# A change to a kernel

A Trainium2 kernel in raw Bass. Each change is traced through the code before it is run; then its result is given, and at the end why.

## The inputs

From the reference program:

~~~python
D_MODEL = 1024
BATCH = 1
SEQ = 256
DEPTH = 2
N_META = 16
BLOCK = 128
PAD = BLOCK - N_META
ROPE_THETA = 10000.0
NORM_EPS = 1e-6
MASK_VALUE = -1e30
MLA_HEADS = 8
MLA_Q_LORA = 256
MLA_KV_LORA = 128
MLA_NOPE = 64
MLA_ROPE = 32
MLA_V = 64
MLA_QK = MLA_NOPE + MLA_ROPE
SB_HEADS = 8
SB_HEAD_DIM = 64
DIFF_HEADS = 4
DIFF_HEAD_DIM = 64
DIFF_V_DIM = 2 * DIFF_HEAD_DIM
N_BRANCHES = 3
MLA_OUT = MLA_HEADS * MLA_V
SB_OUT = SB_HEADS * SB_HEAD_DIM
DIFF_QK = DIFF_HEADS * 2 * DIFF_HEAD_DIM
DIFF_OUT = DIFF_HEADS * DIFF_V_DIM
BRANCH_WIDTH = MLA_OUT + SB_OUT + DIFF_OUT
D_FF = 4 * D_MODEL
IN_SIZES = (MLA_Q_LORA, MLA_KV_LORA, MLA_ROPE,
            SB_OUT, SB_OUT, SB_OUT,
            DIFF_QK, DIFF_QK, DIFF_OUT,
            N_BRANCHES * D_MODEL)
IN_COLS = sum(IN_SIZES)
MOBA_HEAD_DIM = 128
MOBA_HEADS = D_MODEL // (2 * MOBA_HEAD_DIM)
MOBA_BLOCK = 256
MOBA_TOPK = 3
MOBA_QBLOCK = 32
GLA_DV = 128
GLA_HEADS = D_MODEL // (2 * GLA_DV)
GLA_DK = GLA_DV // 2
def setup_inputs(seed=0):
    out = dict(first_inputs(seed))
    for name, value in second_inputs(seed + 1).items():
        if name != "x":
            out[name + "_2"] = value
    return out
def setup_inputs(seed=0):
    import zlib
    import numpy as np
    out = dict(_drawn_inputs(seed))
    spreads = {}
    factors = {'mla_cq_norm_g': 8.0,
     'mla_ckv_norm_g': 6.136,
     'mla_q_norm_g': 8.0,
     'mla_k_norm_g': 7.693,
     'diff_q_norm_g': 3.447,
     'diff_k_norm_g': 3.57,
     'diff_out_norm_g': 3.11,
     'gate_b': 6.011,
     'rpe_bias_2': 10.772,
     'ev_gk_b_2': 8.0,
     'ev_norm_2': 27.923,
     'od_a_log_2': 3.989,
     'od_norm_2': 34.313}
    for name, (base, spread) in spreads.items():
        noise = np.random.default_rng([zlib.crc32(name.encode()), seed]).standard_normal(out[name].shape)
        drawn = base * np.exp(spread * noise) if base else spread * noise
        out[name] = __import__('jax').numpy.asarray(drawn.astype(out[name].dtype))
    for name, factor in factors.items():
        out[name] = (out[name] * factor).astype(out[name].dtype)
    return out
~~~

## The kernel

This version passes the check below. Parts that the changes do not touch are left out, as marked.

~~~python
import math
from contextlib import contextmanager
import numpy as np
import concourse.bass as bass
from concourse import mybir
F32 = mybir.dt.float32
ALU = mybir.AluOpType
ACT = mybir.ActivationFunctionType
AX = mybir.AxisListType.X
P = 128
D = 1024
DC = D // P
SEQ = 256
META = 16
T = META + SEQ
DEPTH = 2
# ... lines 17 to 19 left out
TILES = [(0, META), (META, P), (META + P, P)]
# ... lines 21 to 26 left out
NE, TOPK, NG = 64, 6, 8
ROUTED_SCALE = 2.5
ALPHA = float((2 * DEPTH) ** 0.25)
CH = 64
WSLOT = 2048
BIG = 1e30
# ... lines 33 to 38 stand in the diff
    large = exact + (np.log(d / exact) / math.log(2048 / exact) * 16).astype(np.int32)
    return np.where(dist < exact, dist, np.minimum(large, 31))
# ... lines 41 to 47 left out
def shape_constants():
# ... lines 49 to 82 left out
    oh = np.zeros((P, 512))
    j = np.arange(SEQ)
# ... lines 85 to 91 stand in the diff
    at, out = 0, {}
    for n, w in parts:
        out[n] = (at, w)
        at += w
    return out, at
# ... lines 97 to 103 stand in the diff
         ("ln_ffn_b_2", 16), ("ev_gk_b_2", 2), ("ev_norm_2", 1), ("od_conv_w_2", 96), ("od_norm_2", 1), ("c_2", 8)]
COL_AT, COL_N = columns_of(COL_W)
# ... lines 106 to 112 left out
    for L in range(DEPTH):
# ... lines 114 to 134 left out
class Done:
    def __init__(self, nc, name, known):
        self.sem, self.n, self.known = nc.alloc_semaphore(name), 0, known.get(name, {})
        self.at, self.turns, self.loop = {}, {}, None
    def up(self, instruction, *what):
        instruction.then_inc(self.sem, 1)
        self.n += 1
        if what:
            self.at[what] = self.n
        return self.n
    def mark(self, *what):
        self.at[what] = self.n
    def of(self, *what):
        return self.known.get(what, 1)
# ... lines 149 to 151 left out
        what, i = self.loop
        return self.n + self.turns_of(*what) * i
    def turns_of(self, *what):
        return self.known.get(("turns",) + what, 1)
class Ring:
# ... lines 157 to 160 left out
    def landed(self, n):
        return self.ready[n % self.depth], 16 * (n // self.depth + 1)
def advance(steps, n):
    for _ in range(n):
        next(steps, None)
def run(steps):
    for _ in steps:
        pass
# ... lines 169 to 171 left out
def build(nc, io, out_ap, known):
    te, ve, ac, po, sp = nc.tensor, nc.vector, nc.scalar, nc.gpsimd, nc.sync
    sb = nc.alloc_sbuf_tensor
    PS = nc.alloc_psum_tensor("PS", [P, 8, 512], F32)
    CST, COLS, ROWS = sb("CST", [P, CONST_N], F32), sb("COLS", [P, COL_N], F32), sb("ROWS", [P, ROW_N], F32)
    RTR, GKW, RPE = sb("RTR", [P, DEPTH, DC, NE], F32), sb("GKW", [16, 256], F32), sb("RPE", [32, 4], F32)
    NTI = sb("NTI", [P, DEPTH], mybir.dt.int32)
    EIDI = sb("EIDI", [P, DEPTH, 4 + NOV], mybir.dt.int32)
    LAM = sb("LAM", [P, 8], F32)
    X, H = sb("X", [P, DC, T], F32), sb("H", [P, DC, T], F32)
    MODS = sb("MODS", [P, 6 + DEPTH * 48], F32)
    MOD = MODS[:, 6:].rearrange("p (l c) -> p l c", l=DEPTH)
# ... lines 184 to 196 stand in the diff
    stored = nc.alloc_semaphore("stored")
    EPOCHS = DEPTH + 1
    PES = [Done(nc, f"pe_done{e}", known) for e in range(EPOCHS)]
    VES = [Done(nc, f"ve_done{e}", known) for e in range(EPOCHS)]
    ACS = [Done(nc, f"ac_done{e}", known) for e in range(EPOCHS)]
    POS = Done(nc, "po_done", known)
# ... lines 203 to 215 left out
    def cst(name, parts=P):
        a, w = CONST_AT[name]
        return CST[0:parts, a:a + w]
# ... lines 219 to 227 left out
    S = SEQ
# ... lines 229 to 248 left out
    def gates(c, n=1):
# ... lines 250 to 269 left out
    E_LG, E_BC, E_KE, E_QE, E_KN = [area(14080 + 512 * j, 2, S) for j in range(5)]
# ... lines 271 to 287 left out
    class At:
        def __init__(self):
            self.at = 0
        def get(self, *dims):
            self.at += int(np.prod(dims))
            return area(self.at - int(np.prod(dims)), *dims)
    ar = At()
# ... lines 295 to 306 stand in the diff
    B_GU, B_X, B_D = 4, 5, (6, 7)
    def weights(L, e):
        return [io["experts"][L, e, which] for which in range(3)]
    def weights_at(L, e):
        return [io["experts"][L, bass.ds(e, 1), which].rearrange("o p w -> (o p) w") for which in range(3)]
    @contextmanager
    def repeat(engine, done, n, *what):
        before = done.n
        with engine.Fori(0, n) as i:
            done.loop = what, i
            yield i
            done.loop = None
        done.turns[what] = done.n - before
        if isinstance(n, int):
            done.n = before + n * done.turns[what]
    def tensor_program():
        PE, VE, AC = PES[0], VES[0], ACS[0]
        owed, turn, held = [[] for _ in range(8)], [0], []
# ... lines 325 to 327 left out
        def mm(out, lhsT, rhs, start=True, stop=True):
            return te.matmul(out, lhsT, rhs, start=start, stop=stop, skip_group_check=True)
        def transposed(out, src):
            n = src.shape[0]
            return te.matmul(out, src, ident[0:n, 0:n], start=True, stop=True, is_transpose=True, skip_group_check=True)
        def bank(what, *readers):
# ... lines 334 to 337 left out
            for done, label in owed[b]:
                te.wait_ge(done.sem, done.of(*label))
# ... lines 340 to 348 left out
        def used(n=None):
            dense_at[uses[0] - 1 if n is None else n] = (PES.index(PE), PE.n)
        def sum_k(out, lhs, rhs, more=True):
# ... lines 352 to 357 left out
        def feature_steps(what, src, kc, width, n_slots, readers):
            for s in range(n_slots):
                n, slot = uses[0], take(kc, 256)
                for j in range(2):
                    label = what + (2 * s + j,)
# ... lines 363 to 368 left out
        def token_steps(what, src, kc, tiles, n_slots, readers, step=256):
            for s in range(n_slots):
                use, slot = uses[0], take(kc, step)
                for t, (t0, n) in enumerate(tiles):
                    label = what + (s, t)
# ... lines 374 to 691 left out
        def odd_mixer():
# ... lines 693 to 708 left out
            def by_head(what, t, lhs, rhs, readers):
                for q in range(2):
                    label = (what, t, q)
# ... lines 712 to 790 left out
        def moe_layer(L):
            ring = experts[L]
            n = [0]
            def expert(k, w):
                n[0] += 1
                te.wait_ge(*ring.landed(n[0] - 1))
# ... lines 797 to 817 left out
            for bk in (4, 5):
                for done, label in owed[bk]:
                    te.wait_ge(done.sem, done.of(*label))
# ... lines 821 to 824 left out
                PE.up(m, "shared gate up", L, bk)
            for b in range(8):
# ... lines 827 to 832 stand in the diff
                for t in range(2):
                    m = sum_k(PS[:, 2 * t + q, :], [M_EX[:, 1, k, t * P:(t + 1) * P] for k in range(2)],
                              [slot[:, k, 512 * q:512 * q + 512] for k in range(2)])
# ... lines 836 to 844 stand in the diff
                    w = [slots(2 * g + e, DC, 256) for e in range(2)]
# ... lines 846 to 850 left out
            def down(slots, what):
                w = [slots(e, 2, D) for e in range(2)]
                for q in range(2):
                    for f in range(2):
                        for e in range(2):
# ... lines 856 to 872 stand in the diff
                    te.wait_ge(*ring.landed(first + j))
                    return ring.slot(first + j, k, w)
                return of
            def landed_in(first, i):
                def of(j, k, w):
                    sem, count = ring.landed(first + j)
# ... lines 879 to 920 stand in the diff
        def moe_end(L):
# ... lines 922 to 928 stand in the diff
                    for e in range(2):
                        m = mm(PS[e * CAP:(e + 1) * CAP, B_D[q], :], M_HB[:, f, e * CAP:(e + 1) * CAP],
                               w[e][:, f, 512 * q:512 * q + 512], start=f == 0, stop=f == 1)
                PE.up(m, "last down", L, q)
            for q in range(2):
                te.wait_ge(VE.sem, VE.of("last ye", L, q))
                for t in range(2):
                    m = mm(PS[:, 2 * t + q, :], M_PWT[:, t, :], M_YE[:, q, :], start=False, stop=False)
                PE.up(m, "summed", L, q)
            for b in range(8):
                owed[b] = []
            te.wait_ge(VE.sem, VE.of("y", L, 0))
            te.wait_ge(AC.sem, AC.of("y", L, 1))
            te.wait_ge(VE.sem, VE.of("y", L, 2))
            te.wait_ge(AC.sem, AC.of("y", L, 3))
            for c in range(DC):
                o = bank(("yt", L, c), VE)
                for t in range(2):
                    m = transposed(o[:, t * P:(t + 1) * P], M_Y[:, t, c * P:(c + 1) * P])
                PE.up(m, "yt", L, c)
            layer_norm(("ffn ln", L))
        te.wait_ge(first_loads, 64)
        te.wait_ge(VE.sem, VE.of("acc zeroed"))
        for L in range(DEPTH):
            first_layer(L)
        te.wait_ge(VE.sem, VE.of("ff2 ends", DEPTH - 1))
        ada_sum(PS[:, 0, 0:6], ("last ada sums",))
        te.wait_ge(VE.sem, VE.of("modulations"))
        te.wait_ge(later_loads, 64)
        even_mixer()
        moe_layer(0)
        PE, VE, AC = PES[1], VES[1], ACS[1]
        moe_end(0)
        odd_mixer()
        moe_layer(1)
        PE, VE, AC = PES[2], VES[2], ACS[2]
        moe_end(1)
    def vector_program():
        PE, VE, AC = PES[0], VES[0], ACS[0]
        def own():
            ve.wait_ge(VE.sem, VE.so_far())
# ... lines 970 to 987 left out
        def norm_rope(what, TMt, gain, d, nope, cos, sin, work, L):
# ... lines 989 to 999 left out
            x1, x2 = TMt[:, :, :, nope:nope + hf], TMt[:, :, :, nope + hf:d]
# ... lines 1001 to 1032 left out
        def ada_chunks(s, turn):
            sem, count = ada_landed[s], turn
# ... lines 1035 to 1169 left out
                ve.wait_ge(AC.sem, AC.of("gates", L, br))
# ... lines 1171 to 1482 left out
        def moe_layer(L):
# ... lines 1484 to 1527 left out
            own()
            VE.up(ve.tensor_tensor(M_WT, M_WT, sm.broadcast_to([P, 2, NE]), ALU.mult))
# ... lines 1530 to 1536 stand in the diff
            own()
# ... lines 1538 to 1543 stand in the diff
                VE.up(ve.tensor_scalar(M_FROM, M_CNT, float(q * CAP), None, ALU.is_gt))
                own()
                VE.up(ve.tensor_tensor(M_XE, M_XE, M_FROM, ALU.add))
# ... lines 1547 to 1549 left out
            VE.up(ve.tensor_scalar(M_EVEN, cst("entry")[:, 0:NOV:2], M_FROM[:, NE - 1:NE], None, ALU.is_lt))
# ... lines 1551 to 1553 left out
            VE.up(ve.tensor_scalar(M_NT[:, 1:2], M_NT[:, 0:1], 1.0, None, ALU.add))
            own()
# ... lines 1556 to 1565 stand in the diff
            ve.wait_ge(AC.sem, AC.of("shared sigmoid", L))
            VE.up(ve.tensor_tensor(ex, ex, gp, ALU.mult))
# ... lines 1568 to 1610 stand in the diff
                VE.up(ve.tensor_tensor(M_HM, M_HM, PS[:, B_GU, 256:512], ALU.mult), *what, "hidden")
                if before:
# ... lines 1613 to 1633 stand in the diff
            ve.wait_ge(PE.sem, PE.of("summed", L, 1))
            for t in range(2):
                VE.up(ve.tensor_copy(M_Y[:, t, 0:512], PS[:, 2 * t, :]), "y", L, 2 * t)
            for c in range(DC):
                VE.up(ve.tensor_scalar(X2[:, c, :], X2[:, c, :], ALPHA, None, ALU.mult))
            own()
            for c in range(DC):
                ve.wait_ge(PE.sem, PE.of("yt", L, c))
                VE.up(ve.scalar_tensor_tensor(X2[:, c, :], ps("yt", L, c)[:, 0:S], MOD[:, L, 40 + c:41 + c], X2[:, c, :], ALU.mult, ALU.add),
                      "yt", L, c)
            own()
            layer_norm(("ffn ln", L), lambda c: col("ln_ffn_g_2", 8 * L + c), lambda c: col("ln_ffn_b_2", 8 * L + c))
# ... lines 1646 to 1655 left out
        for L in range(DEPTH):
            first_layer(L)
        ve.wait_ge(PE.sem, PE.of("last ada sums"))
        VE.up(ada_out(PS[:, 0, 0:6], slice(96, 102)))
        own()
        for L in range(DEPTH):
# ... lines 1662 to 1666 left out
        own()
# ... lines 1668 to 1680 stand in the diff
        Copy, Exp, Ln, Square, Abs, Sigmoid = ACT.Copy, ACT.Exp, ACT.Ln, ACT.Square, ACT.Abs, ACT.Sigmoid
        def own():
            if AC.n:
                ac.wait_ge(AC.sem, AC.so_far())
        def act(dst, src, f, bias=0.0, scale=1.0):
            return ac.activation(dst, src, f, bias=bias, scale=scale)
# ... lines 1687 to 1689 left out
        def inverse_root(what, sums, width, n):
            ac.wait_ge(PE.sem, PE.of(*sums))
# ... lines 1692 to 1709 left out
        def norm_rope(what, TMt, d, work, L, between=iter(())):
# ... lines 1711 to 1804 left out
                    ac.wait_ge(VE.sem, VE.of("sb", L, h))
# ... lines 1806 to 1810 left out
                    ac.wait_ge(VE.sem, VE.of("sb", L, h, "logits"))
# ... lines 1812 to 1846 left out
            ac.wait_ge(PE.sem, PE.of(what, "sums"))
            AC.up(act(ST[:, 0:S], ps(what, "sums")[:, 0:S], Copy, scale=1.0 / D), what, "mean")
# ... lines 1849 to 1868 left out
        def even_mixer():
# ... lines 1870 to 1892 left out
            def gla():
# ... lines 1894 to 1902 left out
                last = E_BC.rearrange("p a (n c) -> p a n c", c=CH)[:, :, :, CH - 1]
# ... lines 1904 to 1982 left out
        def moe_layer(L):
            ac.wait_ge(PE.sem, PE.of("router", L))
            AC.up(act(M_SC, ps("router", L)[:, 0:2 * NE].rearrange("p (t e) -> p t e", t=2), Sigmoid), "router", L)
            for t in range(2):
# ... lines 1987 to 2012 stand in the diff
            turns = ac.value_load(NTI[0:1, L:L + 1], min_val=1, max_val=1 + NOV // 2)
            with repeat(ac, AC, turns, "more", L) as i:
                pair(("more", L), lambda done, label: done.of(*label) + done.turns_of("more", L) * i)
            ac.wait_ge(PE.sem, PE.of("before more", L) + PE.turns_of("more", L) * turns)
            ac.wait_ge(VE.sem, VE.of("before more", L) + VE.turns_of("more", L) * turns)
        def moe_end(L):
            ac.wait_ge(PE.sem, PE.of("summed", L, 1))
            for t in range(2):
                AC.up(act(M_Y[:, t, 512:1024], PS[:, 2 * t + 1, :], Copy), "y", L, 2 * t + 1)
            ac.preload_act_table_set("natural_log_exp_and_others")
            layer_norm(("ffn ln", L))
        cut = CONST_AT["mb_add"][0]
        ac.dma_start(X[:], io["xT"]).then_inc(first_loads, 16)
        ac.dma_start(COLS[:], io["cols"]).then_inc(first_loads, 16)
# ... lines 2027 to 2037 left out
        for L in range(DEPTH):
# ... lines 2039 to 2042 left out
        PE, VE, AC = PES[1], VES[1], ACS[1]
# ... lines 2044 to 2046 left out
        PE, VE, AC = PES[2], VES[2], ACS[2]
# ... lines 2048 to 2051 left out
    def gpsimd_program():
        PE, VE, AC = PES[0], VES[0], ACS[0]
        for L in range(DEPTH):
            if L:
                po.wait_ge(VE.sem, VE.of("ff2 ends", L - 1))
            POS.up(po.memset(QTM, 0.0))
            POS.up(po.memset(KTM, 0.0), "mla zeroed", L)
            po.wait_ge(PE.sem, PE.of("mla", L, MLA_H - 1, "out"))
            po.wait_ge(VE.sem, VE.of("attended a", L))
            POS.up(po.memset(DQ, 0.0))
            POS.up(po.memset(DK, 0.0), "diff zeroed", L)
        po.wait_ge(VE.sem, VE.of("even rb", 2))
        po.wait_ge(AC.sem, AC.of("even rb", 3))
        po.dma_start(skew, E_RB).then_inc(skew_stored, 16)
        po.wait_ge(skew_stored, 16)
        for h in range(4):
# ... lines 2068 to 2073 stand in the diff
            for n in range(loads[0], loads[0] + count):
                if n >= dense.depth:
                    epoch, use = dense_at.get(n - dense.depth, (0, 1))
                    sp.wait_ge(PES[epoch].sem, use)
                rows, columns = DENSE[n][3], DENSE[n][5]
                size = rows // P * columns
                sp.dma_start(WD[:, n % dense.depth, 0:size], io["dense"][n, :, 0:size]).then_inc(dense.ready[n % dense.depth], 16)
            loads[0] += count
        def ada_load(L, i, first):
            for s in range(ADA):
                sp.dma_start(WM[:, s], io["ada"][L, 3 * (first + i) + s]).then_inc(ada_landed[s], 16)
        def first_layer(L):
            VE = VES[0]
            load(38)
            for i in range(4):
                load(4)
                if i == 0:
                    sp.wait_ge(VE.sem, VE.of("h2", L))
                else:
                    sp.wait_ge(VE.sem, VE.of("ff1 ada", L) + VE.turns_of("ff1", L) * (i - 1))
                ada_load(L, i, 0)
            for i in range(4):
                load(4)
                if i == 0:
                    sp.wait_ge(VE.sem, VE.of("ff1 ends", L))
                else:
                    sp.wait_ge(VE.sem, VE.of("ff2 ada", L) + VE.turns_of("ff2", L) * (i - 1))
# ... lines 2101 to 2105 left out
        def moe_layer(L):
            PE, VE = PES[L], VES[L]
            ring = experts[L]
            def fill(n, src):
                sem, _ = ring.landed(n)
                sp.dma_start(WM[:, n % ring.depth], src).then_inc(sem, 16)
            def used(label, count=0):
                sp.wait_ge(PE.sem, PE.of(*label) + count)
# ... lines 2114 to 2120 left out
            fill(6, e[1][1])
            used(("shared gate up", L, 5))
# ... lines 2123 to 2132 stand in the diff
                after(("gu", 0))
                fill(n, of(0, 0))
                fill(n + 1, of(0, 1))
                after(("gu", 1))
                fill(n + 2, of(1, 0))
                fill(n + 3, of(1, 1))
# ... lines 2139 to 2150 stand in the diff
                return sp.value_load(EIDI[0:1, L, bass.ds(at, 1)], min_val=0, max_val=NE - 1)
# ... lines 2152 to 2162 stand in the diff
        even_mixer()
        sp.wait_ge(VES[0].sem, VES[0].of("modulations"))
        moe_layer(0)
        odd_mixer()
        sp.wait_ge(PES[1].sem, PES[1].of("kv", 1, 1))
        sp.wait_ge(VES[1].sem, VES[1].of("kv", 1, 1, 1))
        moe_layer(1)
        sp.wait_ge(stored, 16)
# ... lines 2171 to 2175 left out
    counts = {done.sem.name: {**done.at, **{("turns",) + what: n for what, n in done.turns.items()}}
# ... lines 2177 to 2181 left out
def kernel(**inputs):
    import concourse.bacc as bacc
    from concourse.bass_utils import run_bass_kernel_spmd
    get = {k: np.asarray(v) for k, v in inputs.items()}
# ... lines 2186 to 2190 left out
    tokens = np.concatenate([get["meta_tokens"], get["x"][0]], 0)
# ... lines 2192 to 2205 left out
    _, known = program({})
    nc, _ = program(known)
# ... lines 2208 to 2210 left out
~~~

## The check

Each version is built for the chip and then run in the instruction-level simulator with its race detector on. The run must end, and the outputs must be finite and agree with the reference within bounds. A version can fail by a data race, a semaphore race, a deadlock, NaN or inf, wrong values, a read of memory that it has not written, or a refusal by the build. The simulator fills memory that was never written with NaN and refuses most reads of bytes that still belong to an earlier tile.

## Change 1, to the kernel above

~~~diff
--- before.py
+++ after.py
@@ -33,6 +33,8 @@
 CAP = 64
 NOV = SEQ * TOPK // (CAP + 1) + 1
 NENT = NE + NOV
+STATIC = 6
+OUTSIDE = 512
 def rpe_bucket(dist):
     exact = 16
     d = np.maximum(dist, 1).astype(np.float32)
@@ -85,7 +87,8 @@
     oh[rpe_bucket(SEQ - 1 - j), j] = 1
     c["bucket_rev"] = oh
     c["before"] = i[:, None] < i[None]
-    c["iota64"] = np.broadcast_to(np.arange(CAP)[None], (P, CAP))
+    c["iota"] = np.broadcast_to(np.arange(SEQ)[None], (P, SEQ))
+    c["token"] = np.arange(P)[:, None] + np.array([[0, P]]) - OUTSIDE
     c["entry"] = np.broadcast_to(np.arange(NOV)[None], (P, NOV))
     return {n: np.asarray(v, np.float32) for n, v in c.items()}
 def columns_of(parts):
@@ -97,7 +100,7 @@
 CONST_W = [("ident", P), ("ones", P), ("causal_add", SW), ("strict_neg", SW), ("strict_add", SW), ("scan_keep", SW),
            ("mla_cos", 48), ("mla_sin", 48), ("df_cos", 96), ("df_sin", 96), ("mb_add", 384), ("cum", P),
            ("chunk_ones", P), ("strictT", P), ("levelT", 6 * P), ("gla_causalT", CH), ("gla_keep", SEQ),
-           ("bucket_rev", 512), ("before", P), ("iota64", CAP), ("entry", NOV)]
+           ("bucket_rev", 512), ("before", P), ("iota", SEQ), ("token", 2), ("entry", NOV)]
 CONST_AT, CONST_N = columns_of(CONST_W)
 COL_W = [("ln1_g", 16), ("mla_cq_norm_g", 4), ("mla_ckv_norm_g", 2), ("diff_out_norm_g", 2), ("gate_b", 48),
          ("ln2_g", 16), ("ada_b_2", 96), ("ln_mix_g_2", 16), ("ln_mix_b_2", 16), ("ln_ffn_g_2", 16),
@@ -184,13 +187,13 @@
     CA = sb("CA", [P, DC], F32)
     ST = sb("ST", [P, 512], F32)
     EPSC = sb("EPSC", [P, 4], F32)
-    ARENA_N = 19800
+    ARENA_N = 19608
     AR = sb("AR", [P, ARENA_N], F32)
     WD, WM = sb("wdense", [P, 4, WSLOT], F32), sb("wmoe", [P, 6, WSLOT], F32)
     first_loads, later_loads = nc.alloc_semaphore("first_loads"), nc.alloc_semaphore("later_loads")
     dense = Ring(WD, 4, [nc.alloc_semaphore(f"dense_landed{s}") for s in range(4)])
     experts = [Ring(WM, 6, [nc.alloc_semaphore(f"expert_landed{s}_{L}") for s in range(6)]) for L in range(DEPTH)]
-    tails = [[nc.alloc_semaphore(f"tail_landed{s}_{L}") for s in range(2)] for L in range(DEPTH)]
+    tails = [[nc.alloc_semaphore(f"tail_landed{s}_{L}") for s in (1, 2)] for L in range(DEPTH)]
     ADA = 3
     ada_landed = [nc.alloc_semaphore(f"ada_landed{s}") for s in range(ADA)]
     skew_stored, skew_loaded = nc.alloc_semaphore("skew_stored"), nc.alloc_semaphore("skew_loaded")
@@ -295,12 +298,17 @@
     M_SC, M_SE, M_WT = ar.get(2, NE), ar.get(2, 72), ar.get(2, NE)
     M_G8, M_GS, M_GM = ar.get(2, 8, 8), ar.get(2, 12), ar.get(2, 8)
     M_M8, M_RP, M_Y = ar.get(2, 8), ar.get(2, 72), ar.get(2, D)
-    M_RK, M_WA = ar.get(2, NENT + 4), ar.get(2, NENT + 4)
+    M_RK, M_WA = ar.get(2, NENT + 4), ar.get(2, NENT // 2 + 2, 3)
     M_SEL, M_CNT, M_XE = ar.get(2, NE), ar.get(NE), ar.get(NE)
     M_FROM, M_ONES = ar.get(NE), ar.get(NE)
     M_NT, M_EVEN = ar.get(2), ar.get(NOV // 2)
-    M_HT, M_EX, M_XG = ar.get(2, D), ar.get(2, 2, S), ar.get(DC, P)
-    M_PM, M_PW, M_PWT = ar.get(2, 2, CAP), ar.get(2, 2, CAP), ar.get(2, P)
+    M_HT, M_EX, M_XG, M_XT = ar.get(2, D), ar.get(2, 2, S), ar.get(DC, P), ar.get(D)
+    M_PM, M_PWT, M_IW = ar.get(2, 2, CAP), ar.get(2, P), ar.get(NENT // 2 + 2, 3)
+    M_IX = sb("IX", [P, 2], mybir.dt.uint32)
+    M_NUM = ar.get(SEQ)
+    tokens = [nc.dram_tensor(f"tokens{L}", (SEQ, D), F32, kind="Internal").ap() for L in range(DEPTH)]
+    tokens_stored = [nc.alloc_semaphore(f"tokens_stored{L}") for L in range(DEPTH)]
+    tokens_landed = [nc.alloc_semaphore(f"tokens_landed{L}") for L in range(DEPTH)]
     M_HB, M_YE, M_HM = ar.get(2, P), ar.get(2, 512), ar.get(256)
     M_MEM, M_ENT = ar.get(NOV, NE), ar.get(NOV)
     M_T1, M_FP, M_RP1, M_EID = ar.get(NOV, NE), ar.get(NE), ar.get(2, NE), ar.get(4 + NOV)
@@ -827,6 +835,12 @@
                 for done, label in owed[b]:
                     te.wait_ge(done.sem, done.of(*label))
                 owed[b] = []
+            def numbers(p, *label):
+                for t in range(2):
+                    m = mm(PS[:, B_D[1], 0:3], M_PM[:, t], M_WA[:, t, bass.ds(p, 1), :], start=t == 0, stop=t == 1)
+                PE.up(m, *label)
+            te.wait_ge(VE.sem, VE.of("chosen 0", L))
+            numbers(0, "numbers 0", L)
             te.wait_ge(VE.sem, VE.of("shared hidden", L))
             slot = expert(2, D)
             for q in range(2):
@@ -836,9 +850,7 @@
             PE.up(m, "shared down", L)
             def gather(half, what):
                 for c in range(4):
-                    o = PS[:, B_X, c * P:(c + 1) * P]
-                    mm(o, M_HT[:, 0, (4 * half + c) * P:(4 * half + c + 1) * P], M_PM[:, 0], start=True, stop=False)
-                    m = mm(o, M_HT[:, 1, (4 * half + c) * P:(4 * half + c + 1) * P], M_PM[:, 1], start=False, stop=True)
+                    m = transposed(PS[:, B_X, c * P:(c + 1) * P], M_XT[:, (4 * half + c) * P:(4 * half + c + 1) * P])
                 PE.up(m, *what)
             def gate_up(slots, what):
                 for g in range(2):
@@ -856,17 +868,13 @@
                             m = mm(PS[e * CAP:(e + 1) * CAP, B_D[q], :], M_HB[:, f, e * CAP:(e + 1) * CAP],
                                    w[e][:, f, 512 * q:512 * q + 512], start=f == 0, stop=f == 1)
                     PE.up(m, *what, q)
-            def add_up(q):
+            def add_up(q, what):
                 for t in range(2):
                     m = mm(PS[:, 2 * t + q, :], M_PWT[:, t, :], M_YE[:, q, :], start=False, stop=False)
-                return m
+                PE.up(m, *what, q)
             def turn_hidden(what):
                 for f in range(2):
                     m = transposed(PS[:, B_D[0], f * P:(f + 1) * P], M_HM[:, f * P:(f + 1) * P])
-                PE.up(m, *what)
-            def turn_weights(what):
-                for t in range(2):
-                    m = transposed(PS[:, B_D[1], t * P:(t + 1) * P], M_PW[:, t].rearrange("p e s -> p (e s)"))
                 PE.up(m, *what)
             def landed(first):
                 def of(j, k, w):
@@ -879,42 +887,46 @@
                     te.wait_ge(sem, count + 16 * i)
                     return ring.slot(first + j, k, w)
                 return of
-            def pair(what, slots, before, at):
-                PE.mark(*what, "gathered before")
+            def pair(what, p, slots, landings, before, at):
+                PE.at[what + ("added before",)] = PE.n - 1
                 te.wait_ge(AC.sem, at(AC, what + ("x1 read before",)))
                 gate_up(lambda j, k, w: slots(j, k, w), what + ("gu",))
                 if before:
                     te.wait_ge(AC.sem, at(AC, what + ("turned before",)))
                     down(lambda j, k, w: slots(4 + j, k, w), what + ("d",))
-                te.wait_ge(VE.sem, at(VE, what + ("chosen",)))
+                te.wait_ge(tokens_landed[L], landings)
                 gather(0, what + ("x0",))
                 if before:
                     te.wait_ge(VE.sem, at(VE, what + ("ye", 0)))
-                    add_up(0)
+                    add_up(0, what + ("added",))
                 te.wait_ge(AC.sem, at(AC, what + ("x0",)))
                 gather(1, what + ("x1",))
+                te.wait_ge(VE.sem, at(VE, what + ("chosen",)))
                 if before:
                     te.wait_ge(VE.sem, at(VE, what + ("ye", 1)))
-                    add_up(1)
+                numbers(p + 2, *what, "numbers")
+                if before:
+                    add_up(1, what + ("added",))
                 te.wait_ge(VE.sem, at(VE, what + ("hidden",)))
                 turn_hidden(what + ("hb",))
-                te.wait_ge(VE.sem, at(VE, what + ("pw",)))
-                turn_weights(what + ("pwt",))
-            te.wait_ge(VE.sem, VE.of("first chosen", L))
-            te.wait_ge(VE.sem, VE.of("shared hidden", L))
+            te.wait_ge(VE.sem, VE.of("chosen 1", L))
+            numbers(1, "numbers 1", L)
+            te.wait_ge(tokens_landed[L], 16)
             gather(0, ("first x0", L))
             te.wait_ge(AC.sem, AC.of("first x0", L))
             gather(1, ("first x1", L))
             static = lambda done, label: done.of(*label)
-            pair(("pair0", L), landed(3), False, static)
-            pair(("pair1", L), landed(7), True, static)
-            with repeat(te, PE, NE // 2 - 3, "pairs", L) as i:
-                pair(("pairs", L), landed_in(13, i), True,
+            pair(("pair", L, 0), 0, landed(3), 32, False, static)
+            for p in range(1, STATIC):
+                pair(("pair", L, p), p, landed(7 + 6 * (p - 1)), 16 * (p + 2), True, static)
+            n0 = 7 + 6 * (STATIC - 1)
+            with repeat(te, PE, NE // 2 - 1 - STATIC, "pairs", L) as i:
+                pair(("pairs", L), i + STATIC, landed_in(n0, i), 16 * (STATIC + 2) + 16 * i, True,
                      lambda done, label: done.of(*label) + done.turns_of("pairs", L) * i)
             PE.mark("before more", L)
             turns = te.value_load(NTI[0:1, L:L + 1], min_val=1, max_val=1 + NOV // 2)
             with repeat(te, PE, turns, "more", L) as i:
-                pair(("more", L), landed_in(13 + 6 * (NE // 2 - 3), i), True,
+                pair(("more", L), i + (NE // 2 - 1), landed_in(n0 + 6 * (NE // 2 - 1 - STATIC), i), 16 * (NE // 2 + 1) + 16 * i, True,
                      lambda done, label: done.of(*label) + done.turns_of("more", L) * i)
             te.wait_ge(VE.sem, VE.of("before more", L) + VE.turns_of("more", L) * turns)
             te.wait_ge(AC.sem, AC.of("before more", L) + AC.turns_of("more", L) * turns)
@@ -922,7 +934,8 @@
             ring = tails[L]
             def slots(j, k, w):
                 te.wait_ge(ring[j], 16)
-                return WM[:, j, 0:k * w].rearrange("p (k w) -> p k w", k=k)
+                return WM[:, 1 + j, 0:k * w].rearrange("p (k w) -> p k w", k=k)
+            te.wait_ge(VE.sem, VE.of("last weights", L))
             w = [slots(e, 2, D) for e in range(2)]
             for q in range(2):
                 for f in range(2):
@@ -1530,7 +1543,9 @@
             VE.up(ve.memset(M_RK, -1.0))
             VE.up(ve.memset(M_WA, 0.0))
             own()
-            VE.up(ve.tensor_copy(M_WA[:, :, 0:NE], M_WT))
+            for t in range(2):
+                VE.up(ve.tensor_copy(M_WA[:, t, 0:NE // 2, 1:3], M_WT[:, t].rearrange("p (a b) -> p a b", b=2)))
+                VE.up(ve.tensor_copy(M_WA[:, t, :, 0], cst("token")[:, t:t + 1].broadcast_to([P, NENT // 2 + 2])))
             ve.wait_ge(PE.sem, PE.of("ranks", L))
             rk = M_RK[:, :, 0:NE]
             VE.up(ve.scalar_tensor_tensor(rk, ps("ranks", L)[:, 0:2 * NE].rearrange("p (t e) -> p t e", t=2), 1.0, M_SEL, ALU.add, ALU.mult))
@@ -1538,6 +1553,7 @@
             VE.up(ve.tensor_scalar(rk, rk, -1.0, None, ALU.add))
             VE.up(ve.tensor_copy(M_CNT, ps("ranks", L)[:, 2 * NE:3 * NE]), "ranks", L)
             VE.up(ve.memset(M_ONES, 1.0))
+            VE.up(ve.tensor_scalar(M_NUM, cst("iota"), -float(OUTSIDE), None, ALU.add))
             own()
             VE.up(ve.tensor_scalar(M_XE, M_CNT, float(CAP), None, ALU.is_gt))
             for q in (2, 3):
@@ -1556,10 +1572,14 @@
             VE.up(ve.tensor_copy(NTI[:, L:L + 1], M_NT[:, 1:2]), "turns", L)
             for t in range(2):
                 copy(("ht", L, t, 0), M_HT[:, t, 0:512], ps("ht", L, t, 0))
-            def choose(cols, *label):
-                VE.up(ve.tensor_tensor(M_PM, cst("iota64").unsqueeze(1).unsqueeze(1).broadcast_to([P, 2, 2, CAP]),
-                                       M_RK[:, :, cols].unsqueeze(3).broadcast_to([P, 2, 2, CAP]), ALU.is_equal), *label)
-            choose(slice(0, 2), "first chosen", L)
+            def choose(p, *label):
+                VE.up(ve.tensor_tensor(M_PM, cst("iota")[:, 0:CAP].unsqueeze(1).unsqueeze(1).broadcast_to([P, 2, 2, CAP]),
+                                       M_RK[:, :, bass.ds(p * 2, 2)].unsqueeze(3).broadcast_to([P, 2, 2, CAP]), ALU.is_equal), *label)
+            def numbers(p, column, *label):
+                o = PS[:, B_D[1], 0:3]
+                VE.up(ve.tensor_copy(M_IW[:, bass.ds(p, 1), :], o))
+                VE.up(ve.tensor_scalar(M_IX[:, column:column + 1], o[:, 0:1], float(OUTSIDE), float(SEQ - 1), ALU.add, ALU.min), *label)
+            choose(0, "chosen 0", L)
             ex, hb = M_EX[:, 0], M_EX[:, 1]
             gp = PS[:, 4, :].rearrange("p (f s) -> p f s", f=2)
             up = PS[:, 5, :].rearrange("p (f s) -> p f s", f=2)
@@ -1568,43 +1588,58 @@
             own()
             ve.wait_ge(PE.sem, PE.of("shared gate up", L, 5))
             VE.up(ve.tensor_tensor(hb, ex, up, ALU.mult), "shared hidden", L)
+            ve.wait_ge(PE.sem, PE.of("numbers 0", L))
+            numbers(0, 0, "numbers 0", L)
+            choose(1, "chosen 1", L)
+            ve.wait_ge(PE.sem, PE.of("numbers 1", L))
+            numbers(1, 1, "numbers 1", L)
             ent = cst("entry")
             grid = [P, NOV, NE]
             jb = ent.unsqueeze(2).broadcast_to(grid)
-            VE.up(ve.tensor_tensor(M_FP, M_FROM, M_XE, ALU.subtract))
-            VE.up(ve.tensor_scalar(M_RP1, rk, 1.0, None, ALU.add))
-            VE.up(ve.tensor_tensor(M_MEM, jb, M_FROM.unsqueeze(1).broadcast_to(grid), ALU.is_lt))
-            own()
-            VE.up(ve.tensor_tensor(M_T1, jb, M_FP.unsqueeze(1).broadcast_to(grid), ALU.is_lt))
-            own()
-            VE.up(ve.tensor_tensor(M_MEM, M_MEM, M_T1, ALU.subtract))
-            own()
-            def of_entry(out, values):
-                VE.up(ve.tensor_tensor(M_T1, M_MEM, values.unsqueeze(1).broadcast_to(grid), ALU.mult))
-                own()
-                VE.up(ve.tensor_reduce(out, M_T1, AX, ALU.add))
-                own()
-            of_entry(M_ENT, M_FP)
-            VE.up(ve.tensor_tensor(M_ENT, M_ENT, ent, ALU.subtract))
-            own()
-            VE.up(ve.tensor_scalar(M_ENT, M_ENT, -1.0, float(CAP), ALU.add, ALU.mult))
-            for t in range(2):
-                more = M_RK[:, t, NE:NENT]
-                of_entry(more, M_RP1[:, t])
-                VE.up(ve.tensor_tensor(more, more, M_ENT, ALU.add))
-                own()
-                VE.up(ve.tensor_scalar(more, more, -1.0, None, ALU.add))
-                of_entry(M_WA[:, t, NE:NENT], M_WA[:, t, 0:NE])
-            of_entry(M_EID[:, 4:4 + NOV], cst("iota64")[:, 0:NE])
-            for j in range(4):
-                VE.up(ve.memset(M_EID[:, j:j + 1], float(NE - 4 + j)))
-            own()
-            VE.up(ve.tensor_copy(EIDI[:, L, :], M_EID), "entries", L)
-            def pair(what, cols, next_cols, before, at):
-                ve.wait_ge(PE.sem, at(PE, what + ("gathered before",)))
-                VE.up(ve.tensor_tensor(M_PW, M_PM, M_WA[:, :, cols].unsqueeze(3).broadcast_to([P, 2, 2, CAP]), ALU.mult), *what, "pw")
-                own()
-                choose(next_cols, *what, "chosen")
+            def entries():
+                VE.up(ve.tensor_tensor(M_FP, M_FROM, M_XE, ALU.subtract))
+                VE.up(ve.tensor_scalar(M_RP1, rk, 1.0, None, ALU.add))
+                VE.up(ve.tensor_tensor(M_MEM, jb, M_FROM.unsqueeze(1).broadcast_to(grid), ALU.is_lt))
+                own()
+                VE.up(ve.tensor_tensor(M_T1, jb, M_FP.unsqueeze(1).broadcast_to(grid), ALU.is_lt))
+                own()
+                VE.up(ve.tensor_tensor(M_MEM, M_MEM, M_T1, ALU.subtract))
+                own()
+                yield
+                def of_entry(out, values):
+                    VE.up(ve.tensor_tensor(M_T1, M_MEM, values.unsqueeze(1).broadcast_to(grid), ALU.mult))
+                    own()
+                    sums = M_T1 if len(out.shape) == 2 else M_T1.rearrange("p (a b) e -> p a b e", b=2)
+                    VE.up(ve.tensor_reduce(out, sums, AX, ALU.add))
+                    own()
+                of_entry(M_ENT, M_FP)
+                VE.up(ve.tensor_tensor(M_ENT, M_ENT, ent, ALU.subtract))
+                own()
+                VE.up(ve.tensor_scalar(M_ENT, M_ENT, -1.0, float(CAP), ALU.add, ALU.mult))
+                yield
+                for t in range(2):
+                    more = M_RK[:, t, NE:NENT]
+                    of_entry(more, M_RP1[:, t])
+                    VE.up(ve.tensor_tensor(more, more, M_ENT, ALU.add))
+                    own()
+                    VE.up(ve.tensor_scalar(more, more, -1.0, None, ALU.add))
+                    of_entry(M_WA[:, t, NE // 2:NENT // 2, 1:3], M_WT[:, t])
+                    yield
+                of_entry(M_EID[:, 4:4 + NOV], cst("iota")[:, 0:NE])
+                for j in range(4):
+                    VE.up(ve.memset(M_EID[:, j:j + 1], float(NE - 4 + j)))
+                own()
+                VE.up(ve.tensor_copy(EIDI[:, L, :], M_EID), "entries", L)
+            def weights_turned(p):
+                for q in range(2):
+                    half = slice(CAP * q, CAP * q + CAP)
+                    VE.up(ve.tensor_scalar(M_PWT[half].rearrange("p t s -> p (t s)"), M_NUM[half], M_IW[half, bass.ds(p, 1), 0],
+                                           M_IW[half, bass.ds(p, 1), 1 + q], ALU.is_equal, ALU.mult))
+            def pair(what, p, before, at):
+                if before:
+                    ve.wait_ge(PE.sem, at(PE, what + ("added before",)))
+                    weights_turned(p - 1)
+                choose(p + 2, *what, "chosen")
                 ve.wait_ge(AC.sem, at(AC, what + ("sigmoid",)))
                 VE.up(ve.tensor_tensor(M_HM, M_HM, PS[:, B_GU, 0:256], ALU.mult))
                 own()
@@ -1613,21 +1648,29 @@
                     for q in range(2):
                         ve.wait_ge(PE.sem, at(PE, what + ("d", q)))
                         VE.up(ve.tensor_copy(M_YE[:, q, :], PS[:, B_D[q], :]), *what, "ye", q)
+                ve.wait_ge(PE.sem, at(PE, what + ("numbers",)))
+                numbers(p + 2, 0, *what, "numbers")
             static = lambda done, label: done.of(*label)
             own()
-            pair(("pair0", L), slice(0, 2), slice(2, 4), False, static)
-            pair(("pair1", L), slice(2, 4), slice(4, 6), True, static)
-            with repeat(ve, VE, NE // 2 - 3, "pairs", L) as i:
-                pair(("pairs", L), bass.ds(i * 2 + 4, 2), bass.ds(i * 2 + 6, 2), True,
-                     lambda done, label: done.of(*label) + done.turns_of("pairs", L) * i)
+            more_entries = entries()
+            for p in range(STATIC):
+                pair(("pair", L, p), p, p > 0, static)
+                own()
+                advance(more_entries, 1)
+            run(more_entries)
+            own()
+            with repeat(ve, VE, NE // 2 - 1 - STATIC, "pairs", L) as i:
+                pair(("pairs", L), i + STATIC, True, lambda done, label: done.of(*label) + done.turns_of("pairs", L) * i)
             VE.mark("before more", L)
             turns = ve.value_load(NTI[0:1, L:L + 1], min_val=1, max_val=1 + NOV // 2)
             with repeat(ve, VE, turns, "more", L) as i:
-                pair(("more", L), bass.ds(i * 2 + (NE - 2), 2), bass.ds(i * 2 + NE, 2), True,
-                     lambda done, label: done.of(*label) + done.turns_of("more", L) * i)
+                pair(("more", L), i + (NE // 2 - 1), True, lambda done, label: done.of(*label) + done.turns_of("more", L) * i)
             ve.wait_ge(PE.sem, PE.of("before more", L) + PE.turns_of("more", L) * turns)
             ve.wait_ge(AC.sem, AC.of("before more", L) + AC.turns_of("more", L) * turns)
-        def moe_end(L):
+            return lambda: weights_turned(turns + (NE // 2 - 2))
+        def moe_end(L, last_weights):
+            last_weights()
+            VE.mark("last weights", L)
             for q in range(2):
                 ve.wait_ge(PE.sem, PE.of("last down", L, q))
                 VE.up(ve.tensor_copy(M_YE[:, q, :], PS[:, B_D[q], :]), "last ye", L, q)
@@ -1668,13 +1711,13 @@
         VE.up(ve.tensor_copy(X2, x_moved), "modulations")
         own()
         even_mixer()
-        moe_layer(0)
+        last_weights = moe_layer(0)
         PE, VE, AC = PES[1], VES[1], ACS[1]
-        moe_end(0)
+        moe_end(0, last_weights)
         odd_mixer()
-        moe_layer(1)
+        last_weights = moe_layer(1)
         PE, VE, AC = PES[2], VES[2], ACS[2]
-        moe_end(1)
+        moe_end(1, last_weights)
         VE.mark("finished")
     def scalar_program():
         PE, VE, AC = PES[0], VES[0], ACS[0]
@@ -1987,26 +2030,24 @@
                 copy(("ht", L, t, 1), M_HT[:, t, 512:1024], ps("ht", L, t, 1))
             ac.wait_ge(PE.sem, PE.of("shared gate up", L, 4))
             AC.up(act(M_EX[:, 0], PS[:, 4, :].rearrange("p (f s) -> p f s", f=2), Sigmoid), "shared sigmoid", L)
-            def tokens(half, label, count):
+            def x_half(half, label, count):
                 ac.wait_ge(PE.sem, count)
                 AC.up(act(M_XG[:, 4 * half:4 * half + 4, :], PS[:, B_X, :].rearrange("p (c s) -> p c s", c=4), Copy), *label)
-            tokens(0, ("first x0", L), PE.of("first x0", L))
-            tokens(1, ("first x1", L), PE.of("first x1", L))
+            x_half(0, ("first x0", L), PE.of("first x0", L))
+            x_half(1, ("first x1", L), PE.of("first x1", L))
             def pair(what, at):
-                AC.at[what + ("x1 read before",)] = AC.n - (0 if what[0] == "pair0" else 2)
+                AC.at[what + ("x1 read before",)] = AC.n - (0 if what == ("pair", L, 0) else 1)
                 AC.at[what + ("turned before",)] = AC.n
                 ac.wait_ge(PE.sem, at(PE, what + ("gu", 1)))
                 AC.up(act(M_HM, PS[:, B_GU, 0:256], Sigmoid), *what, "sigmoid")
-                tokens(0, what + ("x0",), at(PE, what + ("x0",)))
-                tokens(1, what + ("x1",), at(PE, what + ("x1",)))
+                x_half(0, what + ("x0",), at(PE, what + ("x0",)))
+                x_half(1, what + ("x1",), at(PE, what + ("x1",)))
                 ac.wait_ge(PE.sem, at(PE, what + ("hb",)))
                 AC.up(act(M_HB, PS[:, B_D[0], 0:2 * P].rearrange("p (f s) -> p f s", f=2), Copy), *what, "hb")
-                ac.wait_ge(PE.sem, at(PE, what + ("pwt",)))
-                AC.up(act(M_PWT, PS[:, B_D[1], 0:2 * P].rearrange("p (t s) -> p t s", t=2), Copy), *what, "pwt")
             static = lambda done, label: done.of(*label)
-            pair(("pair0", L), static)
-            pair(("pair1", L), static)
-            with repeat(ac, AC, NE // 2 - 3, "pairs", L) as i:
+            for p in range(STATIC):
+                pair(("pair", L, p), static)
+            with repeat(ac, AC, NE // 2 - 1 - STATIC, "pairs", L) as i:
                 pair(("pairs", L), lambda done, label: done.of(*label) + done.turns_of("pairs", L) * i)
             AC.mark("before more", L)
             ac.wait_ge(VE.sem, VE.of("turns", L))
@@ -2068,6 +2109,37 @@
             for o, n, c0 in ((255, P, 0), (127, 2 * P, P)):
                 src = bass.AP(tensor=skew.tensor, offset=512 * h + o, ap=[[4 * 512 - 1, P], [1, n]])
                 po.dma_start(E_BIAS[:, h, c0:c0 + n], src).then_inc(skew_loaded, 16)
+        def moe_layer(L):
+            PE, VE, AC = PES[L], VES[L], ACS[L]
+            for t in range(2):
+                po.wait_ge(VE.sem, VE.of("ht", L, t, 0))
+                po.wait_ge(AC.sem, AC.of("ht", L, t, 1))
+                po.dma_start(tokens[L][t * P:(t + 1) * P], M_HT[:, t, :]).then_inc(tokens_stored[L], 16)
+            POS.up(po.memset(M_XT, 0.0), "tokens zeroed", L)
+            po.wait_ge(POS.sem, POS.of("tokens zeroed", L))
+            po.wait_ge(tokens_stored[L], 32)
+            def fetch(column):
+                po.indirect_dma_start(M_XT, None, tokens[L],
+                                      bass.IndirectOffsetOnAxis(M_IX[:, column:column + 1], 0)).then_inc(tokens_landed[L], 16)
+            po.wait_ge(VE.sem, VE.of("numbers 0", L))
+            fetch(0)
+            po.wait_ge(VE.sem, VE.of("numbers 1", L))
+            po.wait_ge(PE.sem, PE.of("first x1", L))
+            fetch(1)
+            for p in range(STATIC):
+                po.wait_ge(VE.sem, VE.of("pair", L, p, "numbers"))
+                fetch(0)
+            with po.Fori(0, NE // 2 - 1 - STATIC) as i:
+                po.wait_ge(VE.sem, VE.of("pairs", L, "numbers") + VE.turns_of("pairs", L) * i)
+                fetch(0)
+            po.wait_ge(VE.sem, VE.of("turns", L))
+            turns = po.value_load(NTI[0:1, L:L + 1], min_val=1, max_val=1 + NOV // 2)
+            with po.Fori(0, turns) as i:
+                po.wait_ge(VE.sem, VE.of("more", L, "numbers") + VE.turns_of("more", L) * i)
+                fetch(0)
+            po.wait_ge(tokens_landed[L], 16 * (NE // 2 + 1) + 16 * turns)
+        for L in range(DEPTH):
+            moe_layer(L)
     def sync_program():
         loads = [0]
         def load(count):
@@ -2123,10 +2195,10 @@
             fill(7, e[2][0])
             used(("shared down", L))
             fill(8, e[3][0])
-            used(("pair0", L, "gu", 0))
+            used(("pair", L, 0, "gu", 0))
             fill(9, e[2][1])
             fill(10, e[3][1])
-            used(("pair0", L, "gu", 1))
+            used(("pair", L, 0, "gu", 1))
             fill(11, e[0][2])
             fill(12, e[1][2])
             def turn(n, of, after):
@@ -2139,12 +2211,17 @@
                 after(("d", 1))
                 fill(n + 4, of(2, 0))
                 fill(n + 5, of(2, 1))
+            for p in range(2, STATIC):
+                gates = [weights(L, 2 * p + q) for q in range(2)]
+                downs = [weights(L, 2 * p - 2 + q) for q in range(2)]
+                turn(1 + 6 * p, lambda which, q: (downs if which == 2 else gates)[q][which], lambda label: used(("pair", L, p - 1) + label))
             per = PE.turns_of("pairs", L)
-            with sp.Fori(0, NE // 2 - 3) as i:
-                gates = [weights_at(L, i * 2 + (4 + q)) for q in range(2)]
-                downs = [weights_at(L, i * 2 + (2 + q)) for q in range(2)]
-                turn(13, lambda which, q: (downs if which == 2 else gates)[q][which],
-                     lambda label: sp.wait_ge(PE.sem, PE.of("pair1", L, *label) + per * i))
+            n0 = 1 + 6 * STATIC
+            with sp.Fori(0, NE // 2 - 1 - STATIC) as i:
+                gates = [weights_at(L, i * 2 + (2 * STATIC + q)) for q in range(2)]
+                downs = [weights_at(L, i * 2 + (2 * STATIC - 2 + q)) for q in range(2)]
+                turn(n0, lambda which, q: (downs if which == 2 else gates)[q][which],
+                     lambda label: sp.wait_ge(PE.sem, PE.of("pair", L, STATIC - 1, *label) + per * i))
             sp.wait_ge(VE.sem, VE.of("entries", L))
             turns = sp.value_load(NTI[0:1, L:L + 1], min_val=1, max_val=1 + NOV // 2)
             def entry(at):
@@ -2152,11 +2229,11 @@
             with sp.Fori(0, turns) as i:
                 gates = [weights_at(L, entry(i * 2 + (2 + q))) for q in range(2)]
                 downs = [weights_at(L, entry(i * 2 + q)) for q in range(2)]
-                turn(13, lambda which, q: (downs if which == 2 else gates)[q][which],
+                turn(n0, lambda which, q: (downs if which == 2 else gates)[q][which],
                      lambda label: sp.wait_ge(PE.sem, PE.of("more", L, *label) - per + per * i))
-            sp.wait_ge(PE.sem, PE.of("before more", L) + per * turns)
+            sp.wait_ge(PE.sem, PE.of("more", L, "gu", 0) - per + per * turns)
             for q in range(2):
-                sp.dma_start(WM[:, q],
+                sp.dma_start(WM[:, 1 + q],
                              weights_at(L, entry(turns * 2 + q))[2]).then_inc(tails[L][q], 16)
         for L in range(DEPTH):
             first_layer(L)
~~~

### Trace

1. Hunks in order.
   - Constants: `STATIC = 6`, `OUTSIDE = 512`. `iota64` becomes `iota` (256 wide) and `token` (2 wide) is new.
   - `ARENA_N` shrinks by 192 floats. `tails` is now named after slots 1 and 2.
   - Arena: `M_WA` is `[2, 46, 3]`. `M_XT`, `M_IW` and `M_NUM` are new, `M_PW` is gone. `IX` is uint32 `[P, 2]`. There are two DRAM `tokens` tensors with stored and landed semaphores.
   - Tensor: `numbers` writes `PS[:, B_D[1], 0:3]`, bank 7. `gather` transposes `M_XT`. `turn_weights` is gone, and `pair` is reordered.
   - Vector: `numbers` reads bank 7 into `M_IW` and `M_IX`. `weights_turned` builds `M_PWT`. `entries` is split into steps.
   - Scalar: the `pwt` copy out of bank 7 is gone, and so is its wait.
   - GpSimd: stores tokens and fetches them indirectly. Sync: static turns, and tails in slots 1 and 2.

2. Sizes. NOV = 1536 // 65 + 1 = 24 and NENT = 88, so `NENT // 2 + 2` = 46. At most 13 turns give p = 12 + 31 = 43, and `numbers(p + 2)` reads index 45 of 46. `choose` reads `M_RK` columns 90 and 91 of 92. Constants grow by 256 - 64 + 2 = 194 floats, the arena drops 192, and `IX` adds 8 bytes: net 16 bytes per partition. Growth is small, but no space total is taken here, so the fit is only likely.

3. Do the token numbers come out right? A filled slot sums exactly one `token` value, t - 512. Adding 512 gives t, from 0 to 255. An empty slot sums 0, so 512 is clamped by `min` to 255, a row inside `tokens`. In `weights_turned` the empty slot's 0 equals no value in `M_NUM` (-512 to -257), so its weight is 0. Values and bounds hold.

4. Is `M_XT` overwritten while read? `fetch(1)` waits for `first x1`, after both gathers. In pair p, VE `numbers` waits for PE `numbers`, issued after `gather(1)`, and the next fetch waits for VE `numbers`. Landings: pair 0 needs 32, pair 1 needs 48, pair 5 needs 112, loop trip i needs 128 + 16i. Before pair 6 there are 2 + 6 = 8 fetches, which is 128. The counts match. Each later fetch is issued only after PE has seen the earlier landing, so partial increments cannot satisfy a wait.

5. Is `M_IX` column 0 rewritten under a running fetch? VE's write in pair p follows PE `numbers`, which follows PE's wait on the landing of the preceding fetch. Pair 0 waits for 32, covering both opening fetches.

6. `M_PM`: `choose(p + 2)` rewrites it after VE, at the end of pair p - 1, waited for PE `numbers`. For pair 0 that wait is `numbers 1`. PE in turn waits for `chosen` before reading.

7. `M_PWT`: VE waits on `added before` = PE.n - 1. PE's last increments in a pair are numbers, added 1 and hb; added 1 is second to last, so the count names it. For pair 1 it names pair 0's numbers, and no add has yet happened. PE's add waits for `ye 0`, after `weights_turned`.

8. Scalar marks: a pair increments sigmoid, x0, x1, hb. `AC.n - 1` is x1 and `AC.n` is hb. Both are right for the banks those copies read: 5 and 6.

9. Sync: n0 = 37, so a turn begins in slot 37 % 6 = 1. Tensor's pair 6 also starts at 7 + 30 = 37. The tails go to slots 1 and 2 after the last turn's `gu 0`, the group that reads those slots. That closes the slot reuse.

10. Bank 7 across pairs. Who reads it last in pair p? VE:
   `ve.wait_ge(PE.sem, at(PE, what + ("numbers",)))`
   `numbers(p + 2, 0, *what, "numbers")`
   which reads `PS[:, B_D[1], 0:3]` twice. Who writes it next? In pair p + 1, `down` with q = 1 writes `PS[e * CAP:(e + 1) * CAP, B_D[1], :]`, all 512 columns. Does some wait put the reads before that write?

11. Trip p = 0 then 1 on PE. Pair 0 issues numbers, waits for VE `hidden` and turns the hidden rows into bank 6. Pair 1 waits for AC `x1 read before`, runs `gate_up`, waits for AC `turned before`, and runs `down`. On VE, pair 0 increments `hidden` before it reaches `numbers`, so `hidden` does not cover those reads. Both AC waits cover only AC instructions, and AC's printed pair waits only on PE: gu 1, x0, x1, hb. None of these carries VE's `numbers`.

12. Indirect paths. VE `numbers` releases the GpSimd fetch, whose landing reaches PE at `te.wait_ge(tokens_landed[L], landings)`. In `pair` that line stands after `down`. The VE `chosen` wait of pair 1 also stands after it. The weight landings come from sync DMAs gated on PE (`used(("pair", L, p - 1) + label)`), not on VE `numbers`. The few omitted lines inside `gate_up` are its matmul body, and no changed line there adds a VE wait. The path is missing.

13. The removed block explains the gap. Bank 7 was last read by the scalar `pwt` copy, the final AC increment, so `turned before` = `AC.n` covered it. The reader moved to VE while `down` still waits only on AC.

14. Middle trip, p = 10: the same shape, VE `numbers` of trip i against PE `down` of trip i + 1. The handover into `more` is alike. After the last `more` trip PE waits on VE's full count, so `moe_end` is ordered. The opening calls are ordered too: `numbers 1` waits for `chosen 1`, after VE's read for `numbers 0`, and pair 0 has no `down`.

15. Consequence. The Trainium skill's PSUM page says that a TensorE write and a VectorE read on one bank and quadrant are not arbitrated and must be semaphore-guarded. Here both touch bank 7, all four quadrants, and columns 0 to 2 are shared bytes. In ordinary timing VE may well finish first, as `gate_up` lies between, but that is elapsed time, not an ordering edge. If it were late, `M_IW` and `M_IX` would hold expert output.

16. Ranking. Token values, landing counts, ring slots and buffer reuse close. The missing edge exists in each layer from pair 1 on, before any output is produced. The forecast is a data race on bank 7 between VE's `numbers` reads and the next pair's `down`.

Verdict before the run: it fails with a data race (chance of passing: 10 in 100).

### Result

The version failed with a data race.

~~~text
PsumBankConflict: PSUM bank conflict (core 0): PE WRITE(PS) and the earlier DVE READ(PS) both use PSUM bank 7, partitions 0-31, and nothing orders them: the earlier instruction is DVE instruction #1446 and engine PE is only synchronized with DVE instructions through #1444.
Prior Instruction I-9024 : DVE TensorScalarPtr out=[dt.uint32@IX_set:[[2, 128], [1, 1]]] in=[dt.float32@PS_set+3584:[[4096, 128], [1, 1]], 512, 255] op0=AluOpType.add reverse0=False op1=AluOpType.min reverse1=False apply_transpose=False is_tensor_scalar_addr=False is_scalar_tensor_tensor=False is_tensor_tensor_scan=False negate_second_output=False  update:S[ve_done0]++1
Current Instruction I-3897 :  PE Matmult out=[dt.float32@PS_set+3584:[[4096, 64], [1, 512]]] in=[dt.float32@wmoe_set+10752:[[12288, 128], [1, 512]], dt.float32@AR_set+9660:[[19608, 128], [1, 64]]] start_tensor_calc=True stop_tensor_calc=False tile_size=(128, 64) tile_position=(0, 0) 
~~~

## Trying a fix

Steps 10 to 13 found this fault. The earlier DVE instruction #1446, I-9024, is the add 512, min 255 read in `numbers`. PE is synchronized only through #1444, so I-3897, a 512-column `down` matmul into bank 7, partitions 0-63, lacks an edge. PE needs the previous pair's VE count.

~~~diff
--- before.py
+++ after.py
@@ -894,4 +894,5 @@
                 if before:
                     te.wait_ge(AC.sem, at(AC, what + ("turned before",)))
+                    te.wait_ge(VE.sem, at(VE, what + ("numbers before",)))
                     down(lambda j, k, w: slots(4 + j, k, w), what + ("d",))
                 te.wait_ge(tokens_landed[L], landings)
@@ -1637,4 +1638,5 @@
                                            M_IW[half, bass.ds(p, 1), 1 + q], ALU.is_equal, ALU.mult))
             def pair(what, p, before, at):
+                VE.mark(*what, "numbers before")
                 if before:
                     ve.wait_ge(PE.sem, at(PE, what + ("added before",)))
~~~

The mark records `VE.n` at each pair's start, at or after the previous pair's `numbers`; in both loops the trip's turns are added. PE waits for it before `down`. VE reaches that count without anything from the next pair, so no cycle arises; between static pairs it also counts steps of `entries`, which wait on no PE work. Main risk: a fault hidden later, in the dynamic turns, `moe_end` or layer 1's arena reuse. Chance of passing: 77 in 100.

The patched version failed with a data race.

~~~text
RaceCondition: Single-core race (core 0)
WRITE(AR) without proper synchronization with prior op WRITE(AR) that updates tokens_landed0 to 560, but this WRITE only waited on tokens_landed0 >= 544. The prior op is SDMA packets on SWDGE queue 0 (qPoolDynamic) engines 0,1,2,3,4,5,6,7,8,9,10,11,12,13,14,15 (#45 on engine 0).
Prior Instruction I-12068 :  PL DMACopy out=[dt.float32@AR_set+7730:[[19608, 128], [1, 1024]]] in=[dt.float32@tokens0_set:[[1024, 256], [1, 1024]], dt.uint32@IX_set:[[2, 128], [1, 1]], R[Pool_last_index_12066]] queue=qPoolDynamic mode=Copy oob_is_err=True cce_op=AluOpType.bypass single_packet=False ant_dge_precooked=False  update:S[tokens_landed0]+=16
[cut]
~~~

### A second try, on top of the first

The run shows the bank 7 fault gone; a second fault that it hid now shows. The prior op, I-12068, is a `fetch` into `M_XT`, raising `tokens_landed0` to 560; the later write waited only for 544. The message is cut before naming that write. By `16 * (NE // 2 + 1) + 16 * i`, PE waits for 528 in `more` trip 0 and 544 in trip 1. Fetches before `more` give 2 + 6 + 25 = 33, so its trips land 544 and 560. With two turns, 560 is the last fetch, which no gather consumes; only GpSimd waits for it. The later write is likely layer 0's ending or the odd mixer reusing the arena. The added `fetch` in `more` set this off. PE needs the full landing count before `moe_end`, whose matmuls gate VE and AC.

~~~diff
--- before.py
+++ after.py
@@ -930,4 +930,5 @@
                 pair(("more", L), i + (NE // 2 - 1), landed_in(n0 + 6 * (NE // 2 - 1 - STATIC), i), 16 * (NE // 2 + 1) + 16 * i, True,
                      lambda done, label: done.of(*label) + done.turns_of("more", L) * i)
+            te.wait_ge(tokens_landed[L], 16 * (NE // 2 + 1) + 16 * turns)
             te.wait_ge(VE.sem, VE.of("before more", L) + VE.turns_of("more", L) * turns)
             te.wait_ge(AC.sem, AC.of("before more", L) + AC.turns_of("more", L) * turns)
~~~

PE now waits for 528 + 16 * turns, the total that GpSimd itself awaits, before `last down` and `summed`. VE and AC take those counts before their later arena writes, so the last fetch and its read of `M_IX` are ordered too. The fetch needs only VE's `numbers`, so no cycle arises, and both layers are covered. Remaining risk: the cut message leaves the writer unnamed, and layer 1 may hide a further arena conflict with GpSimd's early `memset` of `M_XT`. Chance of passing: 77 in 100.

The patched version passed the check.

The run confirms both edges together; no run tested the second alone, and the patched version was not run on a chip. It cures both races. `VE.n` at a pair's start also makes `down` wait for steps of `entries`, and the landing wait gives up overlap of the last fetch with the last `down`. "before their later arena writes" is false for one: VE's `last_weights()` writes `M_PWT` before waiting for `last down`, but shares no bytes with `M_XT`.

## Why change 1 failed

By the Trainium skill's PSUM page, two engines on one bank and quadrant are not arbitrated: the next writer needs a semaphore edge from the last reader. Before the change AC's `pwt` copy read last, and `turned before` covered it. A chip can raise an error or corrupt the read, unless `gate_up` in between hides it in time.

The second rule is for DMA: by the skill's DMA page only the full completion count shows that the data has landed, so a buffer is not free for reuse while a fetch into it may still be running, even when nobody uses what was fetched; here a wait for the full count orders the reuse. Before the change no fetch wrote the arena here; the gather took its rows from `M_HT`.

The trace in hindsight. Steps 10 to 13 decided the first fault and hold.

Step 16 is false: "landing counts, ring slots and buffer reuse close". Steps 4 and 5 compare only the landings that a gather consumes. The layer issues 33 + turns fetches, while PE's last landing wait was for 16·(32 + turns), so the last fetch had no waiter but GpSimd. The second run shows the race; the patched version waits for the full count.

Step 12 rested partly on left-out lines of `gate_up`; the first message bears it out. The 16-byte growth in step 2 did no harm, since the build went through.

To carry over. When a change moves the last read of a PSUM bank from one engine to another, check that a wait, or a chain of waits through other engines, orders the next writer after the new reader's last read. For a prefetch that runs ahead of its consumer, compare the fetches issued with the last landing awaited on the path to the buffer's next writer.
